# A change to a kernel

A Trainium2 kernel in Tile for eight cores. Each change is traced through the code before it is run; then its result is given, and at the end why.

## The inputs

From the reference program:

~~~python
D_MODEL = 2048
BATCH = 1
SEQ = 256
DEPTH = 2
MIX_WIDTH = D_MODEL
DN_HEADS = 8
DN_HEAD_DIM = 128
DN_WIDTH = DN_HEADS * DN_HEAD_DIM
DN_CHUNK = 64
SHORT_CONV = 4
POOL_WINDOWS = (2, 4, 8, 16)
POOL_GROUPS = len(POOL_WINDOWS)
POOL_WIDTH = MIX_WIDTH - DN_WIDTH
POOL_GROUP_DIM = POOL_WIDTH // POOL_GROUPS
EVEN_IN = 4 * DN_WIDTH + 2 * DN_HEADS + POOL_WIDTH
CONF_WIDTH = D_MODEL
CONF_WIN = 31
D_FF = 4 * D_MODEL
N_EVEN = (DEPTH + 1) // 2
N_ODD = DEPTH // 2
EPS = 1e-6
kernel_name = 'hybrid_deltanet_pool_conformer_trunk'
_drawn_inputs = setup_float32
def setup_float32(seed: int = 0) -> dict:
    key = jax.random.key(0)
    ks = jax.random.split(key, 24)
    f32 = jnp.float32
    def nrm(k, shape, fan_in):
        return jax.random.normal(k, shape, f32) * fan_in ** -0.5
    def gain(k, shape):
        return 1.0 + 0.05 * jax.random.normal(k, shape, f32)
    dt = jnp.exp(jax.random.uniform(ks[9], (N_EVEN, DN_HEADS), f32, math.log(1e-3), math.log(1e-1)))
    return {
        'x': jax.random.normal(ks[0], (BATCH, SEQ, D_MODEL), f32),
        'norm_mix_pre': gain(ks[1], (DEPTH, D_MODEL)),
        'norm_mix_post': gain(ks[2], (DEPTH, D_MODEL)),
        'norm_mlp_pre': gain(ks[3], (DEPTH, D_MODEL)),
        'norm_mlp_post': gain(ks[4], (DEPTH, D_MODEL)),
        'even_w_in': nrm(ks[5], (N_EVEN, D_MODEL, EVEN_IN), D_MODEL),
        'even_conv': nrm(ks[6], (N_EVEN, SHORT_CONV, 3 * DN_WIDTH), SHORT_CONV),
        'even_a_log': jnp.log(jax.random.uniform(ks[8], (N_EVEN, DN_HEADS), f32, 1.0, 16.0)),
        'even_dt_bias': dt + jnp.log(-jnp.expm1(-dt)),
        'even_dn_norm': gain(ks[10], (N_EVEN, DN_HEAD_DIM)),
        'even_pool_w': nrm(ks[11], (N_EVEN, POOL_GROUPS, POOL_GROUP_DIM, POOL_GROUP_DIM), POOL_GROUP_DIM),
        'even_pool_scale': gain(ks[12], (N_EVEN, POOL_WIDTH)),
        'even_w_out': nrm(ks[13], (N_EVEN, MIX_WIDTH, D_MODEL), MIX_WIDTH),
        'odd_w_in': nrm(ks[14], (N_ODD, D_MODEL, 2 * CONF_WIDTH), D_MODEL),
        'odd_dw': nrm(ks[15], (N_ODD, CONF_WIN, CONF_WIDTH), CONF_WIN),
        'odd_dw_b': 0.02 * jax.random.normal(ks[16], (N_ODD, CONF_WIDTH), f32),
        'odd_ln_g': gain(ks[17], (N_ODD, CONF_WIDTH)),
        'odd_ln_b': 0.02 * jax.random.normal(ks[18], (N_ODD, CONF_WIDTH), f32),
        'odd_w_out': nrm(ks[19], (N_ODD, CONF_WIDTH, D_MODEL), CONF_WIDTH),
        'mlp_w_up': nrm(ks[20], (DEPTH, D_MODEL, D_FF), D_MODEL),
        'mlp_w_down': nrm(ks[21], (DEPTH, D_FF, D_MODEL), D_FF),
    }
def setup_float32(seed=0):
    import zlib
    import numpy as np
    out = dict(_drawn_inputs(seed))
    spreads = {}
    factors = {'odd_dw_b': 2.668, 'odd_ln_b': 5.446}
    for name, (base, spread) in spreads.items():
        noise = np.random.default_rng([zlib.crc32(name.encode()), seed]).standard_normal(out[name].shape)
        drawn = base * np.exp(spread * noise) if base else spread * noise
        out[name] = __import__('jax').numpy.asarray(drawn.astype(out[name].dtype))
    for name, factor in factors.items():
        out[name] = (out[name] * factor).astype(out[name].dtype)
    return out
def setup_inputs():
    return {k: jnp.asarray(v).astype(jnp.bfloat16) for k, v in setup_float32(0).items()}
~~~

## The kernel

This version passes the check below. Parts that the changes do not touch are left out, as marked.

~~~python
import numpy as np
import ml_dtypes
from concourse import mybir, bass
A = mybir.ActivationFunctionType
O = mybir.AluOpType
BF = mybir.dt.bfloat16
F32 = mybir.dt.float32
AX = mybir.AxisListType
G8 = [list(range(8))]
ALL = ("core_a", "core_b", "hbm")
PAIR = ("core_a", "core_b")
EPS = 1e-6
D = 2048
def input_shard_spec():
    return {
        "even_pool_w": (None, PAIR, "hbm", None),
        "even_pool_scale": (None, PAIR),
        "odd_dw": (None, None, ALL),
        "odd_dw_b": (None, ALL),
        "odd_ln_g": (None, ALL),
        "odd_ln_b": (None, ALL),
        "odd_w_out": (None, ALL, None),
        "mlp_w_up": (None, None, ALL),
        "mlp_w_down": (None, ALL, None),
    }
def _bf(a):
    return np.ascontiguousarray(a.astype(ml_dtypes.bfloat16))
# ... lines 28 to 54 left out
def kernel(tc, ins, outs):
# ... lines 56 to 62 left out
    V, S, P, T = nc.vector, nc.scalar, nc.gpsimd, nc.tensor
    x, out = ins["x"][0], outs[0][0]
    E = mybir.EngineType
# ... lines 66 to 68 left out
    def wload(dst, src):
        d = nc.sync.dma_start(out=dst, in_=src)
        if len(wdma) >= pace[0]:
            tc.add_manual_dep(d.ins, wdma[-pace[0]].ins.name, mybir.DependencyInfo(mybir.DependencyClass.Sync, mybir.DependencyReason.DATA), reason="pace")
        for g_ in gates:
            tc.add_manual_dep(d.ins, g_.ins.name, mybir.DependencyInfo(mybir.DependencyClass.Sync, mybir.DependencyReason.DATA), reason="pace")
        gates.clear()
        wdma.append(d)
        return d
    from contextlib import ExitStack
    with ExitStack() as es:
# ... lines 80 to 84 left out
        def bank(dt=F32, n=512, tag="mm", bufs=None):
            if tag != "mm":
                bufs = 1
            return pp.tile([128, n], dt, name="ps_" + tag, tag=tag, bufs=bufs) if bufs else pp.tile([128, n], dt, name="ps_" + tag, tag=tag)
        def small(name, n=1, dt=F32):
            return ap.tile([128, n], dt, name=name, tag="sm%d" % n, bufs=12)
        half = cp.tile([128, 8], F32, name="half")
        V.memset(half[:], -0.5)
        epsc = cp.tile([128, 4], F32, name="epsc")
# ... lines 94 to 96 left out
        def powm(dst, src, n=1):
            P.tensor_tensor(out=dst, in0=src, in1=half[:, 0:n], op=O.pow)
        l0 = ExitStack()
        wa = l0.enter_context(tc.sbuf_pool(name="wa", bufs=1))
        ca = cp.tile([128, 256], BF, name="ca")
        nc.sync.dma_start(out=ca[:], in_=ca_d[:, :])
        grow = wa.tile([16, 128], BF, name="grow")
        nc.scalar.dma_start(out=grow[:], in_=ins["norm_mix_pre"][0].rearrange("(k p) -> k p", p=128))
        xh = [ap.tile([128, D], BF, name="xh", tag="send") for _ in range(2)]
# ... lines 106 to 110 left out
        gpre = cp.tile([128, 3, 256], BF, name="gpre")
        gpost = cp.tile([128, 4, 256], BF, name="gpost")
        def gain(eng, dst, k, l):
            eng.dma_start(out=dst, in_=ins[k][l].rearrange("(b c) -> b c", b=8).partition_broadcast(16))
        w_in = ins["even_w_in"][0].rearrange("(k p) f -> p k f", p=128)
        wab = wa.tile([128, 16, 16], BF, name="wab")
        nc.sync.dma_start(out=wab[:], in_=w_in[:, :, 4096:4112])
        wq = [wp.tile([128, 8, 512], BF, name="wq%d" % i, tag="w") for i in range(2)]
        wxo = wp.tile([128, 2, 2048], BF, name="wxo", tag="w")
        wx = wxo[:, 1, :].rearrange("p (k c) -> p k c", k=16)
        def load_q(k0, m):
            wload(wq[k0 // 8][:, :, m * 128:(m + 1) * 128], w_in[:, k0:k0 + 8, bass.ds(pid * 128 + m * 1024, 128)])
        oh = cp.tile([128, 16], F32, name="oh")
# ... lines 124 to 128 left out
        xr = [cp.tile([128, 256], F32, name="xr%d" % h) for h in range(2)]
        xrb = [wa.tile([128, 256], BF, name="xrb%d" % h) for h in range(2)]
        cb = cp.tile([128, cb_np.shape[1]], BF, name="cb")
        wload(cb[:], cb_d[:, :])
        zsel = cb[:, 0:135]
        upper = cb[:, 135:263]
        lev = cb[:, 263:1031].rearrange("p (a s c) -> p a s c", a=2, s=3)
        for h in range(2):
            nc.sync.dma_start(out=xrb[h][:], in_=x[bass.ds(pid * 16 + h * 128, 16), :].rearrange("t (b c) -> (t b) c", b=8))
        for k0 in (0, 8):
            wload(wx[:, k0:k0 + 8, :], w_in[:, k0:k0 + 8, bass.ds(pid * 128 + 4112, 128)])
        for k0 in (0, 8):
            load_q(k0, 2)
        for k0 in (0, 8):
            load_q(k0, 3)
        rows = wa.tile([16, 128], BF, name="rows")
        sel = cp.tile([16, 2], F32, name="sel")
        P.dma_start(out=sel[:], in_=sel_d[bass.ds(pidg, 1), :, :].rearrange("a f c -> f (a c)"))
        for q in (1, 0, 2):
            P.dma_start(out=rows[4 * q:4 * q + 4, :], in_=ins["even_conv"][0][:, bass.ds(pidg * 128 + q * 1024, 128)])
        adt = cp.tile([128, 2, 8], BF, name="adt")
        P.dma_start(out=adt[:, 0, :], in_=ins["even_a_log"][0].partition_broadcast(128))
        P.dma_start(out=adt[:, 1, :], in_=ins["even_dt_bias"][0].partition_broadcast(128))
        ident = ca[:, 0:128]
        ones = cp.tile([128, 128], F32, name="ones")
        V.memset(ones[:], 1.0)
        pq = wa.tile([128, 3, 260], BF, name="pq")
        V.memset(pq[:, :, 0:3], 0.0)
        blk = cp.tile([128, 128], F32, name="blk")
        def exchange(dst, src, pat, kind, stream):
            with tc.collective(replica_groups=G8, shared_outs=[dst], sems=1, stream=stream) as cc:
                inc = cc.remote_dma_broadcast_einops(dst, src, remote_sem=cc.sems[0], **{kind: pat})
                cc.wait_inc(cc.sems[0], inc, acquire=[dst])
        stb = pp.tile([128, 512], F32, name="stb", tag="st", bufs=1)
        def stat(n=1):
            return bank(tag="y")[:, 0:n]
        def warm(us):
            while us > 0:
                T.matmul(stb[:, 0:256], ident, ca[:], start=True, stop=True)
                us -= 0.131
        via = {}
        def gather(h, hb, us=0, after=None):
            fill(us)
            ptr = bank(BF, 1024, "tr")
            for c in range(2):
                T.transpose(ptr[:, c * 128:(c + 1) * 128], hb[:, c * 128:(c + 1) * 128], ident)
            hsn = ap.tile([128, 2, 8, 16], BF, name="hsn", tag="hsn")
            hsns[h] = V.tensor_copy(hsn[:], ptr[:, 0:256].rearrange("p (c t b) -> p c b t", c=2, b=8))
            src = hsn[:].rearrange("p c b t -> p (c b t)")
            if h in via:
                m_, hall, close = via.pop(h)
                m_.send(hall[:], src, "R p f -> S p R f", "repeat")
                if close:
                    m_.close()
            else:
                hall = ap.tile([128, 8, 256], BF, name="hall", tag="hall", bufs=3)
                exchange(hall[:], src, "R p f -> S p R f", "repeat", "h%d" % h)
            if after is not None:
                after()
            hv = hall[:].rearrange("p r (c b t) -> p c b r t", c=2, b=8)
            return lambda k: hv[:, k % 2, k // 2]
        gT = cp.tile([128, 16], F32, name="gT")
        ptr = bank(BF, 1024, "tr")
        T.transpose(ptr[:, 0:16], grow[:], ident[0:16, 0:16])
        V.tensor_scalar(gT[:], ptr[:, 0:16], D ** 0.5, None, O.mult)
        hT = wa.tile([128, 16, 256], BF, name="hT")
        sq4 = small("sq4", 4)
        pts = [None] * 4
        def sq_part(h, c):
            src = xh[h][:, c * 1024:(c + 1) * 1024]
            jx = ap.tile([128, D], BF, name="jx", tag="recv")
            acc = sq4[:, 2 * c + h:2 * c + h + 1]
            if h == 0:
                S.activation(jx[:, 0:1024], src, A.Square, accum_out=acc)
            else:
                V.scalar_tensor_tensor(jx[:, 0:1024], src, 1.0, src, O.mult, O.mult, accum_out=acc)
        sq_part(0, 0)
        for c in range(2):
            for i in (2 * c, 2 * c + 1):
                pts[i] = bank(BF, 1024)
            for h in range(2):
                for k in range(8 * c, 8 * c + 8):
                    T.transpose(pts[k // 4][:, (k % 4) * 256 + h * 128:(k % 4) * 256 + h * 128 + 128], xh[h][:, k * 128:(k + 1) * 128], ident)
            sq_part(1, c)
            for k in range(8 * c, 8 * c + 8):
                src = pts[k // 4][:, (k % 4) * 256:(k % 4) * 256 + 256]
                if k // 4 % 2 == 0:
                    S.activation(hT[:, k, :], src, A.Copy, scale=gT[:, k:k + 1])
                else:
                    V.tensor_scalar(hT[:, k, :], src, gT[:, k:k + 1], None, O.mult)
        identf = cp.tile([128, 128], F32, name="identf")
        sq_part(0, 1)
        rr = small("rr", 2)
        V.scalar_tensor_tensor(rr[:], sq4[:, 0:2], EPS * D, sq4[:, 2:4], O.add, O.add)
        powm(rr[:], rr[:], 2)
        V.tensor_copy(identf[:], ident)
        def hk0(k):
            return hT[:, k, :]
        rowsb = wa.tile([16, 128], BF, name="rowsb")
        nc.scalar.dma_start(out=rowsb[0:1, :], in_=ins["even_dn_norm"][:, :])
# ... lines 229 to 231 left out
        mw = wa.tile([128, 2, 256], BF, name="mw")
        P.dma_start(out=mw[:], in_=mw_d[bass.ds(pidg, 1), :, :].rearrange("a (h p) f -> p (a h) f", p=128))
        pw = wa.tile([128, 256], BF, name="pw")
        P.dma_start(out=pw[:], in_=ins["even_pool_w"][0, 0])
        rows2 = wa.tile([64, 128], BF, name="rows2")
# ... lines 237 to 244 left out
        wo = wp.tile([128, 2, D], BF, name="wo", tag="w")
# ... lines 246 to 249 left out
        def load_mlp(l):
            wu = ins["mlp_w_up"][l].rearrange("(k p) f -> p k f", p=128)
            wd = ins["mlp_w_down"][l].rearrange("(k p) f -> p k f", p=128)
            up = [wp.tile([128, 4, 1024], BF, name="wup", tag="w") for _ in range(4)]
            dn = [wp.tile([128, 2, D], BF, name="wdn", tag="w") for _ in range(4)]
            todo = [(up[k // 4][:, k % 4, :], wu[:, k, :]) for k in range(16)]
            for c in (slice(0, 1024), slice(1024, 2048)):
                todo += [(dn[k // 2][:, k % 2, c], wd[:, k, c]) for k in range(8)]
            def load(n, *after):
                gates.extend(after)
                for _ in range(min(n, len(todo))):
                    wload(*todo.pop(0))
            return up, dn, load
        F, Q, recvs, hsns = [], [], {}, {}
        def fill(us):
            while us > 0 and F:
                try:
                    us -= next(F[0])
                except StopIteration:
                    F.pop(0)
        def drain():
            fill(1e9)
        def run(g):
            for _ in g:
                pass
        def side(n):
            for _ in range(min(n, len(Q))):
                Q.pop(0)()
        vt = cp.tile([128, 24], F32, name="vt")
# ... lines 279 to 281 left out
        dconv = wa.tile([128, 12, 128], BF, name="dconv")
        def mkconv(m, act=False):
            for n in range(4 * m, 4 * m + 4):
                if act:
                    S.activation(dconv[:, n, :], ident, A.Copy, scale=vt[:, n:n + 1])
                    continue
                V.tensor_scalar(dconv[:, n, :], ident, vt[:, n:n + 1], None, O.mult)
        dr = wa.tile([128, 2, 128], F32, name="dr", tag="gb")
# ... lines 290 to 292 left out
        prm = wa.tile([128, 2, 8], F32, name="prm")
# ... lines 294 to 299 left out
        abs_ = wa.tile([16, 256], F32, name="abs_")
        pm = {}
        def proj(m, k):
            if m not in pm:
                pm[m] = bank()
            T.matmul(pm[m][:, 0:256], wq[k // 8][:, k % 8, m * 128:(m + 1) * 128], hk0(k), start=k == 0, stop=k == 15)
# ... lines 306 to 317 left out
        rb = wa.tile([128, 256], F32, name="rb")
        triu = cp.tile([128, 128], F32, name="triu")
# ... lines 320 to 335 left out
        gb = wa.tile([128, 2, 128], F32, name="gb", tag="gb")
# ... lines 337 to 341 left out
        em = wa.tile([128, 2, 2, 128], F32, name="em")
        egc = small("egc", 4)
        eu = wa.tile([128, 2, 128], F32, name="eu")
        qkv = wa.tile([128, 3, 256], BF, name="qkv")
        ktok = wa.tile([128, 3, 2, 128], BF, name="ktok")
# ... lines 347 to 351 left out
        dgs, kqs, at, attn, TU, a2s, vbs, kxs = [], [], [], [], [], [], [], []
        def conv(m):
            pcv[m] = bank()
            for j in range(4):
                T.matmul(pcv[m][:, 0:256], dconv[:, m * 4 + j, :], pq[:, m, j:j + 256], start=j == 0, stop=j == 3)
        def act(m):
            tnh = wa.tile([128, 256], F32, name="tnh", tag="tnh", bufs=2)
            S.activation(tnh[:], pcv[m][:, 0:256], A.Tanh, scale=0.5)
            V.scalar_tensor_tensor(qkv[:, m, :], tnh[:], 1.0, pcv[m][:, 0:256], O.add, O.mult)
        def tok(m):
            ptk = bank(BF, 1024, "tr")
            for h in range(2):
                T.transpose(ptk[:, h * 128:(h + 1) * 128], qkv[:, m, h * 128:(h + 1) * 128], ident)
            V.tensor_copy(ktok[:, m].rearrange("p h c -> p (h c)"), ptk[:, 0:256])
            if m < 2:
                for h in range(2):
                    j1 = wa.tile([128, 128], BF, name="j1", tag="j1", bufs=2)
                    S.activation(j1[:], ptk[:, h * 128:(h + 1) * 128], A.Square, accum_out=ssk[:, 2 * m + h:2 * m + h + 1])
                V.tensor_scalar(rk[:, 2 * m:2 * m + 2], ssk[:, 2 * m:2 * m + 2], 4 * EPS, None, O.add)
                powm(rk[:, 2 * m:2 * m + 2], rk[:, 2 * m:2 * m + 2], 2)
        def q_dg():
            V.tensor_scalar(qgs[:], rk[:, 1:2], egc[:, 1:2], 128.0 ** -0.5, O.mult, O.mult)
            for h in range(2):
                V.tensor_scalar(dgs[h][:, 2, :], ident, rk[:, h:h + 1], 128.0 ** -0.5, O.mult, O.mult)
            V.tensor_scalar(dgs[1][:, 3, :], ident, qgs[:], None, O.mult)
        def q_part():
            pk = bank(tag="y")
            for h, cs in ((0, slice(0, 128)), (1, slice(128, 384))):
                n = 1 + h
                T.matmul(pk[:, cs], ktok[:, 0, h, :], dgs[h][:, 2:2 + n, :].rearrange("p a f -> p (a f)"), start=True, stop=True)
                S.activation(kqs[h][:, 2:2 + n, :].rearrange("p a f -> p (a f)"), pk[:, cs], A.Copy)
        def q_part2():
            pkk = bank(tag="y")
            for h in range(2):
                T.matmul(pkk[:, h * 128:(h + 1) * 128], kqs[h][:, 0, :], kqs[h][:, 2, :], start=True, stop=True)
            atn = wa.tile([128, 2, 128], BF, name="atn")
            V.tensor_tensor(out=atn[:].rearrange("p h f -> p (h f)"), in0=pkk[:, 0:256], in1=eu[:].rearrange("p h f -> p (h f)"), op=O.mult)
            attn.extend([atn[:, 0, :], atn[:, 1, :]])
        def k_exp(h):
            kx = wa.tile([128, 128], BF, name="kx", tag="kx", bufs=2)
            if h == 0:
                V.tensor_scalar(kx[:], ktok[:, 1, 0, :], rk[:, 2:3], egc[:, 2:3], O.mult, O.mult)
            else:
                V.tensor_scalar(kx[:], ktok[:, 1, 1, :], bk[:, 1:2], egc[:, 1:2], O.mult, O.mult)
            kxs.append(kx)
        def v_beta(h):
            vb = wa.tile([128, 128], BF, name="vb", tag="vb", bufs=2)
            V.tensor_scalar(vb[:], ktok[:, 2, h, :], beta[:, h:h + 1], 0.5, O.mult, O.mult)
            vbs.append(vb)
        pZ = [None]
        def projx(k):
            if k == 0:
                pZ[0] = bank()
            T.matmul(pZ[0][:, 0:256], wx[:, k, :], hk0(k), start=k == 0, stop=k == 15)
        def projz(k):
            if k == 0:
                pZ.append(bank())
            T.matmul(pZ[1][:, 0:256], wq[k // 8][:, k % 8, 384:512], hk0(k), start=k == 0, stop=k == 15)
        xp = wa.tile([128, 2, 128], BF, name="xp")
        xpf = wa.tile([128, 256], BF, name="xpf")
        pooled = wa.tile([128, 256], BF, name="pooled")
        oy = wa.tile([128, 3, 256], BF, name="oy")
        def pj(f, lo, hi):
            for k in range(lo, hi):
                f(k)
                yield 0.131
        def gen_rest():
            pq0, pv0 = (lambda k: proj(0, k)), (lambda k: proj(2, k))
            yield from pj(pq0, 0, 16)
            V.tensor_tensor(out=pq[:, 0, 3:259], in0=pm[0][:, 0:256], in1=rb[:], op=O.mult)
# ... lines 422 to 451 left out
            ppool = bank(tag="y")
            T.matmul(ppool[:, 0:256], xp[:, 0, :], mw[:, 0, :], start=True, stop=False)
            T.matmul(ppool[:, 128:256], xp[:, 1, :], mw[:, 1, 128:256], start=False, stop=True)
            S.activation(pooled[:], ppool[:, 0:256], A.Copy)
            yield 0.2
# ... lines 457 to 470 left out
        def evac(h, dst, src):
            if h == 0:
                return S.activation(dst, src, A.Copy)
            return V.tensor_copy(dst, src)
        F.append(gen_rest())
        fill(0.5)
        ptr = bank(BF, 1024, "tr")
        T.transpose(ptr[:, 0:9], rowsb[0:9, :], ident[0:9, 0:9])
# ... lines 479 to 482 left out
        V.tensor_copy(vt[:, 12:21], ptr[:, 0:9])
        fill(1.0)
        tok(1)
        mkconv(2, True)
# ... lines 487 to 493 left out
        def mkem(h):
            V.tensor_scalar(em[:, h, 0, :], pgr[:, h * 128:(h + 1) * 128], gc[:, h:h + 1], 0.0, O.subtract, O.min)
            V.tensor_scalar(em[:, h, 1, :], pgr[:, h * 128:(h + 1) * 128], gc[:, h:h + 1], 0.0, O.subtract, O.max)
            S.activation(em[:, h, 0, :], em[:, h, 0, :], A.Exp)
            S.activation(em[:, h, 1, :], em[:, h, 1, :], A.Exp, scale=-1.0)
        mkem(0)
        fill(1.0)
        V.tensor_tensor(out=bk[:], in0=rk[:, 2:4], in1=beta[:], op=O.mult)
        for h in range(2):
            dg = wa.tile([128, 4, 128], BF, name="dg", tag="dg", bufs=2)
            V.tensor_scalar(dg[:, 0, :], ident, rk[:, 2 + h:3 + h], None, O.mult)
            V.tensor_scalar(dg[:, 1, :], ident, bk[:, h:h + 1], None, O.mult)
            dgs.append(dg)
        for h in range(2):
            dg = dgs[h]
            pk = bank()
            T.matmul(pk[:, 0:256], ktok[:, 1, h, :], dg[:, 0:2, :].rearrange("p a f -> p (a f)"), start=True, stop=True)
            kq = wa.tile([128, 4, 128], BF, name="kq", tag="kq", bufs=2)
            evac(h, kq[:, 0:2, :].rearrange("p a f -> p (a f)"), pk[:, 0:256])
            kqs.append(kq)
            if h == 0:
                mkem(1)
        S.activation(egc[:, 0:2], gc[:, 0:2], A.Exp)
        S.activation(egc[:, 2:3], gc[:, 0:1], A.Exp, scale=-1.0, bias=gc[:, 2:3])
        fill(0.5)
        for h in range(2):
            kq = kqs[h]
# ... lines 521 to 523 left out
            a2 = wa.tile([128, 2, 128], BF, name="a2", tag="a2", bufs=2)
            V.tensor_tensor(out=a2[:].rearrange("p a f -> p (a f)"), in0=pkk[:, 0:256], in1=em[:, h].rearrange("p a f -> p (a f)"), op=O.mult)
            a2s.append(a2)
            lm = wa.tile([128, 2, 3, 128], BF, name="lm", tag="lm", bufs=2)
            V.tensor_tensor(out=lm[:, :, 0, :], in0=lev[:, :, 0, :], in1=a2[:], op=O.mult)
            tu = wa.tile([128, 2, 128], BF, name="tu", tag="tu", bufs=4)
            V.tensor_tensor(out=tu[:], in0=ident.unsqueeze(1).broadcast_to([128, 2, 128]), in1=lm[:, ::-1, 0, :], op=O.add)
            V.tensor_tensor(out=lm[:, :, 1, :], in0=lev[:, :, 1, :], in1=a2[:], op=O.mult)
            at.append(lm)
            TU.append(tu)
        for h in range(2):
            P.tensor_tensor(out=at[h][:, :, 2, :], in0=lev[:, :, 2, :], in1=a2s[h][:], op=O.mult)
        P.tensor_tensor(out=eu[:], in0=em[:, :, 0, :], in1=upper.unsqueeze(1).broadcast_to([128, 2, 128]), op=O.mult)
        fill(0.8)
        hops = [0]
        def hop():
            hops[0] += 1
            fill(0.6)
        for s in (1, 2):
            X, X2, Z, XV = [None] * 2, [None] * 2, [None] * 2, [None] * 2
            for h in range(2):
# ... lines 545 to 549 left out
                X[h] = wa.tile([128, 2, 128], BF, name="X", tag="X", bufs=2)
                evac(h, X[h][:].rearrange("p a f -> p (a f)"), p1[:, 0:256])
            hop()
            for h in range(2):
# ... lines 554 to 557 left out
                T.matmul(p1[:, 128:256], x_, xt_, start=True, stop=True)
                T.matmul(p1[:, 256:384], ident, Tm, start=True, stop=False)
                T.matmul(p1[:, 256:384], xt_, Tm, start=False, stop=True)
                X2[h] = wa.tile([128, 3, 128], BF, name="X2", tag="X2", bufs=2)
                evac(h, X2[h][:].rearrange("p a f -> p (a f)"), p1[:, 0:384])
            hop()
            for h in range(2):
                x2, x2t, z = X2[h][:, 0, :], X2[h][:, 1, :], X2[h][:, 2, :]
                p1 = bank()
                T.matmul(p1[:, 0:128], x2, x2t, start=True, stop=True)
                T.matmul(p1[:, 128:256], ident, z, start=True, stop=False)
                T.matmul(p1[:, 128:256], x2t, z, start=False, stop=True)
                XV[h] = wa.tile([128, 2, 128], BF, name="XV", tag="XV", bufs=2)
                evac(h, XV[h][:].rearrange("p a f -> p (a f)"), p1[:, 0:256])
            hop()
            for h in range(2):
                x4t, vv = XV[h][:, 0, :], XV[h][:, 1, :]
                p1 = bank()
                T.matmul(p1[:, 128:256], vv, ident, start=True, stop=False)
                T.matmul(p1[:, 128:256], vv, x4t, start=False, stop=True)
                tu = wa.tile([128, 2, 128], BF, name="tu", tag="tu", bufs=4)
                if s == 1:
                    T.matmul(p1[:, 0:128], ident, vv, start=True, stop=False)
                    T.matmul(p1[:, 0:128], x4t, vv, start=False, stop=True)
                    evac(h, tu[:].rearrange("p a f -> p (a f)"), p1[:, 0:256])
                else:
# ... lines 584 to 591 left out
        def w_pool(h):
            wps[h] = []
            for n in range(4):
                wps[h].append(bank())
                for c in range(2):
                    T.matmul(wps[h][n][:], oy[:, 1 + c, h * 128:(h + 1) * 128], wo[:, c, n * 512:(n + 1) * 512], start=c == 0, stop=False)
                    yield 0.263
        class Multi:
            def __init__(self, stream, outs, n):
                self.cx = tc.collective(replica_groups=G8, shared_outs=outs, sems=n, stream=stream)
                self.cc = self.cx.__enter__()
                self.n, self.pend = 0, []
            def send(self, dst, src, pat, kind, prio=1):
                sem = self.cc.sems[self.n]
                self.pend.append((sem, self.cc.remote_dma_broadcast_einops(dst, src, remote_sem=sem, **{kind: pat}), dst, prio))
                self.n += 1
            def a2a(self, recv, send, c0, c1):
                self.send(recv[:, c0:c1], send[:, c0:c1], "R (S p) f -> S (R p) f", "rearrange")
            def wait(self):
                for sem, inc, dst, _ in sorted(self.pend, key=lambda q: q[3]):
                    self.cc.wait_inc(sem, inc, acquire=[dst])
                self.pend.clear()
            def close(self):
                self.wait()
                self.cx.__exit__(None, None, None)
        def new_recv():
            return ap.tile([128, D], BF, name="recv", tag="recv")
        def new_hall():
            return ap.tile([128, 8, 256], BF, name="hall", tag="hall", bufs=3)
        def w_fin(h):
            send = ap.tile([128, D], BF, name="send", tag="send")
            for n in range(4):
                T.matmul(wps[h][n][:], oy[:, 0, h * 128:(h + 1) * 128], wo0[:, n * 512:(n + 1) * 512], start=False, stop=True)
                sent[h] = evac(n % 2, send[:, n * 512:(n + 1) * 512], wps[h][n][:])
                if n % 2:
                    mx.a2a(recvs[h], send, n * 512 - 512, n * 512 + 512)
            if h == 0:
                mx.wait()
        def o_norm(po):
            osq = wa.tile([128, 128], BF, name="osq", tag="osq", bufs=2)
            sso = small("sso")
            S.activation(osq[:], po, A.Square, accum_out=sso[:])
            otk = wa.tile([128, 128], BF, name="otk", tag="otk", bufs=2)
            S.activation(otk[:], po, A.Copy)
            vo = small("vo")
            V.tensor_scalar(vo[:], sso[:], 128 * EPS, None, O.add)
            powm(vo[:], vo[:])
            return otk, vo
        def mkdo(vo):
            if id(vo) in dos:
                return dos[id(vo)]
            do = wa.tile([128, 128], BF, name="do", tag="do", bufs=2)
            V.tensor_scalar(do[:], ident, vo[:], 128.0 ** 0.5, O.mult, O.mult)
            dos[id(vo)] = do
            return do
        dos = {}
        def o_diag(h, otk, vo):
            hs = slice(h * 128, (h + 1) * 128)
            do = mkdo(vo)
            pt = bank(tag="y")
            T.matmul(pt[:, 0:128], otk[:], do[:], start=True, stop=True)
            V.tensor_tensor(out=oy[:, 0, hs], in0=pt[:, 0:128], in1=zg[:, hs], op=O.mult)
        pa = bank()
        T.matmul(pa[:, 0:128], U0, vbs[0][:], start=True, stop=True)
        vn0 = wa.tile([128, 128], BF, name="vn0")
# ... lines 657 to 659 left out
        wTn = wa.tile([128, 128], BF, name="wTn")
        S.activation(wTn[:], pb[:, 0:128], A.Copy, scale=-1.0)
        zt = wa.tile([128, 256], F32, name="zt", tag="tnh", bufs=2)
        zs = wa.tile([128, 256], F32, name="zs", tag="gb")
        F.append(w_pool(0))
        V.tensor_tensor(out=zs[:], in0=pZ[1][:, 0:256], in1=rb[:], op=O.mult)
        S.activation(zt[:], zs[:], A.Tanh, scale=0.5)
        zg = wa.tile([128, 256], F32, name="zg")
        T.matmul(pa[:, 128:256], kxs[0][:], vn0[:], start=True, stop=True)
        st = wa.tile([128, 128], BF, name="st")
# ... lines 670 to 673 left out
        on0 = o_norm(pa[:, 256:384])
        fill(0.5)
        T.matmul(pb[:, 128:256], U1, vbs[1][:], start=True, stop=False)
        T.matmul(pb[:, 128:256], wTn[:], st[:], start=False, stop=True)
        vn1 = wa.tile([128, 128], BF, name="vn1")
        V.tensor_copy(vn1[:], pb[:, 128:256])
        mkdo(on0[1])
        S.activation(blk[:], ca[:, 128:256], A.Copy, scale=1.0 / D)
        fill(0.5)
        T.matmul(pb[:, 256:384], kqs[1][:, 3, :], st[:], start=True, stop=False)
        T.matmul(pb[:, 256:384], attn[1], vn1[:], start=False, stop=True)
        on1 = o_norm(pb[:, 256:384])
        def token_major(h, lhs, rhs_of, ks, split=False, acts=(1, 3), parts=(2, 4)):
            own = split is True
            send = ap.tile([128, D], BF, name="send", tag="send")
            for n in range(4):
                ps = bank()
                if own and n == 1:
                    recvs[h] = new_recv()
                    split = Multi("h%d" % h, [recvs[h][:]], len(parts))
                for i, k in enumerate(ks):
                    T.matmul(ps[:], lhs(k), rhs_of(k)[:, n * 512:(n + 1) * 512], start=i == 0, stop=i == len(ks) - 1)
                    yield 0.263
                if n in acts:
                    sent[h] = S.activation(send[:, n * 512:(n + 1) * 512], ps[:], A.Copy)
                else:
                    V.tensor_copy(send[:, n * 512:(n + 1) * 512], ps[:])
                    side(8)
                if split and n + 1 in parts:
                    split.a2a(recvs[h], send, max([0] + [512 * q for q in parts if q <= n]), n * 512 + 512)
            if split:
                if own:
                    split.close()
                return
            if not pair:
                recv = new_recv()
                exchange(recv[:], send[:], "R (S p) f -> S (R p) f", "rearrange", "h%d" % h)
            else:
                m_, recv = pair.pop(0)
                m_.a2a(recv, send, 0, D)
                m_.wait()
            recvs[h] = recv
        ys, pair = {}, []
        def sum_parts(h, r2=None):
            sum_mm(h)
            sum_sq(h, r2)
        def sum_mm(h, mid=None):
            recv = recvs[h]
            y = bank()
            for j in range(8):
                if j == 6 and mid:
                    mid()
                T.matmul(y[:, 0:256], zsel[:, 7 - j:135 - j], recv[:, j * 256:(j + 1) * 256], start=j == 0, stop=j == 7)
            ys[h] = y
        def sum_sq(h, r2=None):
            y = ys[h]
            jk = ap.tile([128, 256], BF, name="jk", tag="jk")
            ss = small("ss", 4)
            S.activation(jk[:], y[:, 0:256], A.Square, accum_out=ss[:, 0:1], **({} if r2 is None else {'scale': r2[0]}))
            ys[h] = y, ss
        pres = {}
        def norm_pre(h, gi, r2):
            if h not in ys:
                sum_parts(h, r2)
            y, ss = ys.pop(h)
            t = ap.tile([128, 256], F32, name="t", tag="yt")
            V.tensor_tensor(out=t[:], in0=y[:, 0:256], in1=gpost[:, gi, :], op=O.mult)
            if gi == 1:
                jf = ap.tile([128, 256], BF, name="jf", tag="jf", bufs=1)
                V.scalar_tensor_tensor(jf[:], t[:], 2.0, xr[h][:], O.mult, O.mult, accum_out=ss[:, 1:2])
                jk = ap.tile([128, 256], BF, name="jk", tag="jk")
                S.activation(jk[:], t[:], A.Square, accum_out=ss[:, 2:3])
            pres[h] = t, ss, norm_tg(t, gi) if gi == 1 else None
        def norm_tg(t, gi):
            tg = ap.tile([128, 256], F32, name="tg", tag="tg")
            V.tensor_tensor(out=tg[:], in0=t[:], in1=gpre[:, gi, :], op=O.mult)
            return tg
        def reduce_norm(h, gi, r2, mid=None, dst=None, us=1.2, hook=None):
            nst = 3 if gi == 1 else 1
            if h not in pres:
                norm_pre(h, gi, r2)
            t, ss, tg = pres.pop(h)
            fill(1.7 if gi == 1 else 0.5)
            pst = bank(tag="y")
            T.matmul(pst[:, 0:nst], blk[:], ss[:, 0:nst], start=True, stop=True)
            rs = small("rs")
            v = small("v", 4)
            V.tensor_tensor(out=v[:, 0:nst], in0=pst[:, 0:nst], in1=epsc[:, 0:nst], op=O.add)
            powm(rs[:], v[:, 0:1])
            if r2 is not None:
                P.tensor_tensor(out=rs[:], in0=rs[:], in1=r2[0], op=O.mult)
            if mid is not None:
                mid()
            if gi < 3:
                tg = norm_tg(t, gi) if tg is None else tg
                xg = ap.tile([128, 256], F32, name="xg", tag="xg")
                V.tensor_tensor(out=xg[:], in0=xr[h][:], in1=gpre[:, gi, :], op=O.mult)
            if gi == 1:
                qa = small("qa")
                V.scalar_tensor_tensor(qa[:], v[:, 2:3], rs[:], v[:, 1:2], O.mult, O.add)
                v2 = small("v2")
                V.scalar_tensor_tensor(v2[:], qa[:], rs[:], r2[1], O.mult, O.add)
                rn = small("rn")
                V.tensor_scalar(v2[:], v2[:], EPS, None, O.max)
                powm(rn[:], v2[:])
            def update():
                V.scalar_tensor_tensor((dst or xr[h])[:], t[:], rs[:], xr[h][:], O.mult, O.add)
            if gi == 3:
                update()
                return None
            hb = ap.tile([128, 256], BF, name="hb", tag="hb")
            if gi == 1:
                V.scalar_tensor_tensor(tg[:], tg[:], rs[:], xg[:], O.mult, O.add)
                V.tensor_scalar(hb[:], tg[:], rn[:], None, O.mult)
            else:
                V.scalar_tensor_tensor(hb[:], tg[:], rs[:], xg[:], O.mult, O.add)
            if hook is None:
                return gather(h, hb, us, update)
            hk_ = gather(h, hb, us, hook)
            update()
            return hk_
        def mlp_stat(h):
            jk = ap.tile([128, 256], BF, name="jk", tag="jk")
            ss = small("ss")
            S.activation(jk[:], xr[h][:], A.Square, accum_out=ss[:])
            pst = stat()
            T.matmul(pst, blk[:], ss[:], start=True, stop=True)
            vx = ap.tile([128, 2], F32, name="vx", tag="vx", bufs=4)
            V.tensor_scalar(vx[:, 1:2], pst, EPS, None, O.add)
            V.reciprocal(vx[:, 0:1], vx[:, 1:2])
            return vx[:, 0:1], vx[:, 1:2]
        def mlp_up(hk, up, uT):
            for b in range(2):
                ps = bank()
                for m in range(4):
                    mm = 4 * b + m
                    for k in range(16):
                        T.matmul(ps[:, m * 128:(m + 1) * 128], up[k // 4][:, k % 4, mm * 128:(mm + 1) * 128], hk(k), start=k == 0, stop=k == 15)
                        yield 0.066
                for q in range(2):
                    ms = slice(q * 256, q * 256 + 256)
                    rl = ap.tile([128, 256], F32, name="rl", tag="rl")
                    S.activation(rl[:], ps[:, ms], A.Relu)
                    V.tensor_tensor(out=uT[:, 4 * b + 2 * q:4 * b + 2 * q + 2, :].rearrange("p a f -> p (a f)"), in0=rl[:], in1=rl[:], op=O.mult)
                side(8)
        def mlp(h, hk, up, dn, split=False, **kw):
            uT = ap.tile([128, 8, 128], BF, name="uT", tag="uT")
            yield from mlp_up(hk, up, uT)
            yield from token_major(h, lambda k: uT[:, k, :], lambda k: dn[k // 2][:, k % 2, :], range(8), split, **kw)
        drain()
        recvs[0], recvs[1], hl_ = new_recv(), new_recv(), new_hall()
        mx = Multi("h0", [recvs[0][:], recvs[1][:], hl_[:]], 5)
        via[0] = mx, hl_, True
        o_diag(0, *on0)
        w_fin(0)
        load0(4, sent[0])
        F.append(w_pool(1))
        fill(0.6)
        o_diag(1, *on1)
        drain()
# ... lines 834 to 838 left out
        dwt = cp.tile([128, 62], F32, name="dwt")
        T.transpose(ptr[:, 0:62], rows2[0:62, :], ident[0:62, 0:62])
        V.tensor_scalar(dwt[:], ptr[:, 0:62], 0.5, None, O.mult)
        l0.close()
        wb = es.enter_context(tc.sbuf_pool(name="wb", bufs=1, reuse_waits="tile"))
        wi = wb.tile([128, 16, 512], BF, name="wi")
        w_odd = ins["odd_w_in"][0].rearrange("(k p) f -> p k f", p=128)
        wo2 = wb.tile([128, 2, D], BF, name="wo2")
        ddw = wb.tile([128, 62, 128], BF, name="ddw")
        uu = wb.tile([128, 2, 288], BF, name="uu")
        hk, r2 = [None] * 2, [None] * 2
        hk[0] = reduce_norm(0, 0, None, lambda: warm(1.6), us=0)
        load0(4, hsns[0])
        r2[0] = mlp_stat(0)
        warm(0.8)
        hk[1] = reduce_norm(1, 0, None, lambda: F.append(mlp(0, hk[0], up, dn, True)))
        fill(1.0)
        r2[1] = mlp_stat(1)
        load0(10, hsns[1])
        pace[0] = 2
        for e in range(2):
            for q in range(4):
                wload(wi[:, 4 * q:4 * q + 4, e * 256:(e + 1) * 256], w_odd[:, 4 * q:4 * q + 4, bass.ds(pid * 256 + e * 2048, 256)])
        for e in range(2):
            for q in range(2):
                wload(wo2[:, e, q * 1024:(q + 1) * 1024], ins["odd_w_out"][0][e * 128:(e + 1) * 128, q * 1024:(q + 1) * 1024])
        V.memset(uu[:, :, 0:30], 0.0)
        lnh = cp.tile([128, 6], F32, name="lnh")
        V.tensor_scalar(lnh[:, 0:4], vt[:, 15:19], 0.5, None, O.mult)
        V.tensor_scalar(lnh[:, 4:6], vt[:, 15:17], -0.5, None, O.mult)
        for n in range(62):
            if n % 2:
                Q.append(lambda n=n: S.activation(ddw[:, n, :], ident, A.Copy, scale=dwt[:, n:n + 1]))
            else:
                Q.append(lambda n=n: V.tensor_scalar(ddw[:, n, :], ident, dwt[:, n:n + 1], None, O.mult))
        side(16)
        drain()
        F.append(mlp(1, hk[1], up, dn, True))
        fill(3.3)
        hk[0] = reduce_norm(0, 1, r2[0], us=3.4)
        def odd_in(h, hk):
            gate = bank()
            th = ap.tile([128, 256], F32, name="th", tag="th", bufs=1)
            for m in (2, 3, 0, 1):
                ps = gate[:, m * 128 - 256:m * 128 - 128] if m > 1 else bank()[:, 0:128]
                for k in range(16):
                    T.matmul(ps, wi[:, k, m * 128:(m + 1) * 128], hk(k), start=k == 0, stop=k == 15)
                    yield 0.066
                if m == 3:
                    S.activation(th[:], gate[:, 0:256], A.Tanh, scale=0.5)
                if m < 2:
                    V.scalar_tensor_tensor(uu[:, m, 30 + h * 128:158 + h * 128], th[:, m * 128:(m + 1) * 128], 1.0, ps, O.add, O.mult)
        def new_sta():
            return ap.tile([128, 8, 2], F32, name="sta", tag="sta")
        def odd_conv(h, m_, sta):
            pc = bank()
            for e in range(2):
                for j in range(31):
                    T.matmul(pc[:, e * 128:(e + 1) * 128], ddw[:, 2 * j + e, :], uu[:, e, h * 128 + j:h * 128 + j + 128], start=j == 0, stop=j == 30)
                    yield
            cv = ap.tile([128, 2, 128], F32, name="cv", tag="cv")
            sq = ap.tile([128, 2, 128], F32, name="sq", tag="sq", bufs=1)
            for e in range(2):
                S.activation(cv[:, e, :], pc[:, e * 128:(e + 1) * 128], A.Identity, bias=vt[:, 19 + e:20 + e])
                S.activation(sq[:, e, :], pc[:, e * 128:(e + 1) * 128], A.Square, bias=vt[:, 19 + e:20 + e])
            yield
            fill(0.4)
            pst = stat(2)
            for n, src in enumerate((cv, sq)):
                for e in range(2):
                    T.matmul(pst[:, n:n + 1], src[:, e, :], ones[:, 0:1], start=e == 0, stop=e == 1)
            sts = ap.tile([128, 2], F32, name="sts", tag="sts")
            stsi[h] = V.scalar_tensor_tensor(sts[:], pst, 1.0 / D, epsc[:, 2:4], O.mult, O.add)
            m_.send(sta[:], sts[:], "R p f -> S p R f", "repeat", 0)
            for e in range(2):
                V.tensor_scalar(cv[:, e, :], cv[:, e, :], lnh[:, e:e + 1], None, O.mult)
            lnin[h] = cv, sta
        lnin, stsi = {}, {}
        def adv(g, n=99):
            for _ in range(n):
                if next(g, 1):
                    return
        def odd_ln(h, cv, sta, mid=None):
            tot = small("tot", 2)
            V.tensor_reduce(tot[:], sta[:].rearrange("p r s -> p s r"), AX.X, O.add)
            va = small("va")
            V.scalar_tensor_tensor(va[:], tot[:, 0:1], tot[:, 0:1], tot[:, 1:2], O.mult, O.subtract)
            V.tensor_scalar(va[:], va[:], -1.0, EPS, O.mult, O.max)
            rl_ = small("rl_", 2)
            powm(rl_[:, 0:1], va[:])
            V.tensor_tensor(out=rl_[:, 1:2], in0=rl_[:, 0:1], in1=tot[:, 0:1], op=O.mult)
            dd = ap.tile([128, 2, 128], F32, name="dd", tag="dd", bufs=1)
            for n in range(2):
                V.tensor_scalar(dd[:, n, :], identf[:], rl_[:, n:n + 1], None, O.mult)
            if mid is not None:
                mid()
            prb = bank()
            T.matmul(prb[:, 0:256], ones[:], dd[:].rearrange("p a f -> p (a f)"), start=True, stop=True)
            V.tensor_tensor(out=cv[:], in0=cv[:], in1=prb[:, 0:128].unsqueeze(1).broadcast_to([128, 2, 128]), op=O.mult)
            ul = ap.tile([128, 2, 128], BF, name="ul", tag="ul")
            th = ap.tile([128, 2, 128], F32, name="th2", tag="th", bufs=1)
            for e in range(2):
                V.scalar_tensor_tensor(cv[:, e, :], prb[:, 128:256], lnh[:, 4 + e:5 + e], cv[:, e, :], O.mult, O.add)
                S.activation(th[:, e, :], cv[:, e, :], A.Tanh, bias=lnh[:, 2 + e:3 + e])
            for e in range(2):
                V.tensor_scalar(cv[:, e, :], cv[:, e, :], lnh[:, 2 + e:3 + e], None, O.add)
            V.scalar_tensor_tensor(ul[:], th[:], 1.0, cv[:], O.add, O.mult)
            return ul
        def odd_out(h, ul, split=False):
            return token_major(h, lambda k: ul[:, k, :], lambda k: wo2[:, k, :], range(2), split, (1, 3) if h else (1, 2, 3))
        def finish(h):
            hb = ap.tile([128, 256], BF, name="ob", tag="hb")
            if h:
                sum_mm(h, lambda: warm(1.2))
                sum_sq(h, r2[h])
            reduce_norm(h, 3, r2[h], dst=hb)
            fin = ap.tile([128, 8, 256], BF, name="fin", tag="hall", bufs=3)
            dst = out[h * 128:(h + 1) * 128, :].rearrange("(r t) (b c) -> r (t b) c", t=16, b=8).rearrange("r p c -> p r c")
            if h == 0:
                exchange(fin[:], hb[:], "R p f -> S p R f", "repeat", "h%d" % h)
                nc.sync.dma_start(out=dst, in_=fin[:])
                return
            with tc.collective(replica_groups=G8, shared_outs=[fin[:]], sems=2, stream="h1") as cc:
                incs = [cc.remote_dma_broadcast_einops(fin[q:q + 64], hb[q:q + 64, :], remote_sem=cc.sems[q // 64], repeat="R p f -> S p R f") for q in (0, 64)]
                for q in (0, 64):
                    cc.wait_inc(cc.sems[q // 64], incs[q // 64], acquire=[fin[q:q + 64]])
            for q in (0, 64):
                nc.sync.dma_start(out=dst[q:q + 64], in_=fin[q:q + 64])
        up1, dn1, load1 = load_mlp(1)
        pace[0] = 3
        load1(5, hsns[0])
        drain()
        load1(9, sent[1])
        hl_, sta = new_hall(), new_sta()
        mA = Multi("h1", [hl_[:], sta[:]], 2)
        via[1] = mA, hl_, False
        oi = odd_in(0, hk[0])
        adv(oi, 36)
        norm_pre(1, 1, r2[1])
        run(oi)
        cg = odd_conv(0, mA, sta)
        adv(cg, 28)
        hk[1] = reduce_norm(1, 1, r2[1], lambda: adv(cg, 34), us=0, hook=lambda: adv(cg, 1))
        adv(cg)
        load1(8, stsi[0])
        mA.close()
        F.append(odd_in(1, hk[1]))
        warm(1.2)
        u0 = odd_ln(0, *lnin[0], mid=lambda: fill(2.0))
        drain()
        run(odd_out(0, u0, True))
        load1(4, sent[0])
        hl_, sta = new_hall(), new_sta()
        mB = Multi("h0", [hl_[:], sta[:]], 2)
        via[0] = mB, hl_, False
        cg = odd_conv(1, mB, sta)
        adv(cg, 40)
        norm_pre(0, 2, None)
        adv(cg, 8)
        hk[0] = reduce_norm(0, 2, None, lambda: adv(cg, 14), us=0)
        warm(1.3)
        adv(cg)
        load1(6, stsi[1])
        mB.close()
        warm(0.8)
        F.append(mlp(0, hk[0], up1, dn1))
        u1 = odd_ln(1, *lnin[1], mid=lambda: fill(2.0))
        fill(3.2)
        run(odd_out(1, u1, True))
        fill(3.3)
        r2[0] = mlp_stat(0)
        hk[1] = reduce_norm(1, 2, None, us=2.3)
        fill(1.0)
        r2[1] = mlp_stat(1)
        drain()
        F.append(mlp(1, hk[1], up1, dn1, True, parts=(2, 3, 4)))
        fill(3.3)
        finish(0)
        drain()
        finish(1)
~~~

## The check

Each version is built for the chip and then run in the instruction-level simulator with its race detector on. The run must end, and the outputs must be finite and agree with the reference within bounds. A version can fail by a data race, a semaphore race, a deadlock, NaN or inf, wrong values, a read of memory that it has not written, or a refusal by the build. The simulator fills memory that was never written with NaN and refuses most reads of bytes that still belong to an earlier tile. Tile gives a tile its slot at its first write; tiles of one tag take their slots in the order in which the code first writes them, while other ready work may be reordered; a deadlock over slots is found when the kernel is built. The race detector takes semaphore waits and drains, with what follows from them, as order. Queue order serves between TensorE's matmuls and transposes, except in the row-tile case below; on another engine it does not order a compute instruction's write after an earlier compute instruction's read, whatever the distance. It also counts as data races, when nothing orders them, two engines on one PSUM bank and 32-partition quadrant, reads included; two matmuls from different row tiles of one tiling mode into one bank and quadrant; and two Pool instructions in which different Q7 cores both read or both write the same 16 partitions, the cores being counted from each operand's start partition. A wait on an engine's compute instruction covers its earlier compute instructions. Most reads of SBUF or PSUM bytes last written under another tensor's name are refused, padding included.

## Change 1, to the kernel above

~~~diff
--- before.py
+++ after.py
@@ -172,6 +172,8 @@
             ptr = bank(BF, 1024, "tr")
             for c in range(2):
                 T.transpose(ptr[:, c * 128:(c + 1) * 128], hb[:, c * 128:(c + 1) * 128], ident)
+            if after is not None:
+                after()
             hsn = ap.tile([128, 2, 8, 16], BF, name="hsn", tag="hsn")
             hsns[h] = V.tensor_copy(hsn[:], ptr[:, 0:256].rearrange("p (c t b) -> p c b t", c=2, b=8))
             src = hsn[:].rearrange("p c b t -> p (c b t)")
@@ -183,8 +185,6 @@
             else:
                 hall = ap.tile([128, 8, 256], BF, name="hall", tag="hall", bufs=3)
                 exchange(hall[:], src, "R p f -> S p R f", "repeat", "h%d" % h)
-            if after is not None:
-                after()
             hv = hall[:].rearrange("p r (c b t) -> p c b r t", c=2, b=8)
             return lambda k: hv[:, k % 2, k // 2]
         gT = cp.tile([128, 16], F32, name="gT")
@@ -902,14 +902,13 @@
                 S.activation(cv[:, e, :], pc[:, e * 128:(e + 1) * 128], A.Identity, bias=vt[:, 19 + e:20 + e])
                 S.activation(sq[:, e, :], pc[:, e * 128:(e + 1) * 128], A.Square, bias=vt[:, 19 + e:20 + e])
             yield
-            fill(0.4)
             pst = stat(2)
             for n, src in enumerate((cv, sq)):
                 for e in range(2):
                     T.matmul(pst[:, n:n + 1], src[:, e, :], ones[:, 0:1], start=e == 0, stop=e == 1)
             sts = ap.tile([128, 2], F32, name="sts", tag="sts")
             stsi[h] = V.scalar_tensor_tensor(sts[:], pst, 1.0 / D, epsc[:, 2:4], O.mult, O.add)
-            m_.send(sta[:], sts[:], "R p f -> S p R f", "repeat", 0)
+            m_[0].send(sta[:], sts[:], "R p f -> S p R f", "repeat", 0)
             for e in range(2):
                 V.tensor_scalar(cv[:, e, :], cv[:, e, :], lnh[:, e:e + 1], None, O.mult)
             lnin[h] = cv, sta
@@ -964,6 +963,9 @@
                     cc.wait_inc(cc.sems[q // 64], incs[q // 64], acquire=[fin[q:q + 64]])
             for q in (0, 64):
                 nc.sync.dma_start(out=dst[q:q + 64], in_=fin[q:q + 64])
+        def step(g, n):
+            for _ in range(n):
+                next(g)
         up1, dn1, load1 = load_mlp(1)
         pace[0] = 3
         load1(5, hsns[0])
@@ -973,33 +975,36 @@
         mA = Multi("h1", [hl_[:], sta[:]], 2)
         via[1] = mA, hl_, False
         oi = odd_in(0, hk[0])
-        adv(oi, 36)
+        step(oi, 39)
+        sum_mm(1)
+        step(oi, 14)
+        sum_sq(1, r2[1])
         norm_pre(1, 1, r2[1])
         run(oi)
-        cg = odd_conv(0, mA, sta)
-        adv(cg, 28)
-        hk[1] = reduce_norm(1, 1, r2[1], lambda: adv(cg, 34), us=0, hook=lambda: adv(cg, 1))
-        adv(cg)
+        cg = odd_conv(0, [mA], sta)
+        adv(cg, 9)
+        hk[1] = reduce_norm(1, 1, r2[1], lambda: adv(cg, 42), us=0, hook=lambda: adv(cg))
         load1(8, stsi[0])
         mA.close()
-        F.append(odd_in(1, hk[1]))
-        warm(1.2)
-        u0 = odd_ln(0, *lnin[0], mid=lambda: fill(2.0))
+        oi = odd_in(1, hk[1])
+        F.append(oi)
+        u0 = odd_ln(0, *lnin[0], mid=lambda: fill(2.9))
         drain()
+        mB, sta = [], new_sta()
+        cg = odd_conv(1, mB, sta)
+        adv(cg, 24)
         run(odd_out(0, u0, True))
         load1(4, sent[0])
-        hl_, sta = new_hall(), new_sta()
-        mB = Multi("h0", [hl_[:], sta[:]], 2)
-        via[0] = mB, hl_, False
-        cg = odd_conv(1, mB, sta)
-        adv(cg, 40)
+        hl_ = new_hall()
+        mB.append(Multi("h0", [hl_[:], sta[:]], 2))
+        via[0] = mB[0], hl_, False
+        adv(cg, 39)
         norm_pre(0, 2, None)
-        adv(cg, 8)
-        hk[0] = reduce_norm(0, 2, None, lambda: adv(cg, 14), us=0)
-        warm(1.3)
         adv(cg)
         load1(6, stsi[1])
-        mB.close()
+        hk[0] = reduce_norm(0, 2, None, lambda: warm(1.3), us=0)
+        warm(1.3)
+        mB[0].close()
         warm(0.8)
         F.append(mlp(0, hk[0], up1, dn1))
         u1 = odd_ln(1, *lnin[1], mid=lambda: fill(2.0))
~~~

### Trace

1. Hunks in order.
 - `gather`: `after()` moves from behind the send to between the transposes (bank `tr`) and the `hsn` copy.
 - `odd_conv`: `fill(0.4)` goes, and `m_` becomes a list read as `m_[0]` when the `sta` send is traced.
 - `step(g, n)` is new: a plain `next` loop.
 - Half 1 before its second norm: `adv(oi, 36)` becomes `step(oi, 39)`, `sum_mm(1)`, `step(oi, 14)`, `sum_sq`. It touches tags `mm`, `th`, `jk`, `sm4`.
 - First conv: 9 + 42 + rest, with the rest run in the hook.
 - `odd_in(1)`/`odd_ln(0)`: `warm(1.2)` goes, `fill(2.0)` becomes 2.9. Tag `th` (bufs=1), banks `mm`.
 - Second conv: 24 trips before `odd_out(0)`, 39 after, rest before the norm. `mB` is a list filled later, and `sta` is created earlier.

2. `after()` in `gather`. Two kinds of callable arrive.
 - With no hook it is `update`, a VectorE write of `xr[h]` from `t`, `rs` and `xr[h]`. `xg` was read from `xr` before that, and `hb` is already written. Neither `ptr` nor `hsn` is touched, and Tile derives the read/write edges.
 - With a hook, `update()` still runs after `gather` returns. Nothing else in the gather read what `after` writes, so the move closes.

3. The hook `adv(cg)` for half 0. `odd_conv` yields None 62 times in the matmul loop and once after the activations: 63 trips. `next(g, 1)` is falsy at each, so 9 + 42 = 51, and `adv(cg)` does matmuls 52 to 62, the activations, the statistics and the send, then stops.
 - Does the hook need the live `tr` bank? It uses `pc` (tag `mm`) and `stat(2)` (tag `y`, one buffer). The earlier `y` tile is `pst` of `reduce_norm`, whose only reader is `V.tensor_tensor(out=v[:, 0:nst], in0=pst...)`, already traced. No cycle.
 - `stsi[0]` is set in the hook, before `load1(8, stsi[0])`.

4. Semaphores of `mA`. The order of sends is reversed: `sta` takes `sems[0]`, `hall` takes `sems[1]`. Each `pend` entry carries its own semaphore and increment, two semaphores were requested, and `wait` sorts by priority and waits for both. All cores trace the same program, so indices agree. For `mB` it is likewise `sta` first, then `hall`. No semaphore is shared.

5. `step(oi, 39)`. `odd_in` has 4 × 16 = 64 yields, each 0.066, so plain `next` cannot run out at 39 + 14 = 53. (The old `adv` returned at the first truthy yield, so it moved one trip.)
 - Trips 1–32 fill `gate` (m = 2, 3); trip 33 first issues the tanh into `th`, then starts `ps` for m = 0; 39 is inside m = 0.
 - `sum_mm(1)` takes a bank for `y`; `recvs[1]` was set and its Multi closed in the earlier `drain()`.
 - Trip 49 issues the first `uu` write and takes the m = 1 bank. Banks in use are `y`, one `ps`, and `gate` until the tanh. `wps` already holds four `mm` banks at once, so the slots suffice.
 - `sum_sq` replaces `ys[1]` by the pair, and `norm_pre` tests `if h not in ys` and pops two values. Shapes agree.

6. `uu` for both convs. Conv 0 reads columns j to j+127, at most 157; columns 0–29 come from the memset and 30–157 from `odd_in(0)`, completed by `run(oi)`. Conv 1 reads 128 to 285; `odd_in(1)` writes 158–285 and `drain()` precedes `adv(cg, 24)`. Every byte has a writer traced before its read.

7. Tag `th`, bufs=1, is the place that needs care. `fill(2.9)` runs 44 trips (44 × 0.066 = 2.904). The old 2.0 ran 31, short of the tanh. Now trip 33 writes `odd_in(1)`'s `th` inside `odd_ln(0)`'s `mid`, and its readers, the two `uu` writes, are traced only in `drain()`. Between them `odd_ln` first writes `th2` in the same single slot.
 - Can this cycle? `th2` waits for `th`'s two readers. They need matmuls 45–64, which need `wi`, `hk[1]` and an `mm` bank for m = 1.
 - That bank is first written after `prb`. `prb` needs `dd`, which needs only `tot`, `va` and `rl_`, all before `th2`. `prb`'s readers are the `cv` multiply and the two `cv` updates; none reads `th2`.
 - The `uu` writes share no tile with `odd_ln`. So `th` can be released without `th2`, provided VectorE's later `uu` writes are placed ahead of the `ul` operation waiting on `th2`.
 - Tracing is complete before scheduling, and ready work other than same-tag first writes may be reordered, so that placement is open. On ScalarE the blocked `th2` tanh has nothing behind it that `th`'s readers need. The dependency graph is acyclic.

8. `pc` of conv 1 across `odd_out(0)`. After 24 trips the group e = 0 is open in its own bank; `token_major` takes other `mm` banks. The Trainium skill's PSUM page states that a `first_mm` matmul clears only its own 2 KiB bank over the quadrants written, so `odd_out`'s starts do not touch `pc`. Group e = 0 ends at trip 31 before e = 1 starts in that bank. `odd_out`'s four banks are evacuated without needing `pc`, so no slot wait closes on itself.

9. `mB` as an empty list. `m_[0]` is read only past trip 63. 24 + 39 = 63 stops at the yield after the activations; the append comes before that `adv`, and the send happens in the later `adv(cg)`. `sta` is the same object in `Multi` and `send`, with no write before the collective. `odd_out(0)`'s own `h0` Multi closes before `mB` opens on `h0`, and `mA` on `h1` is closed too.

10. Rest of half 0. `norm_pre(0, 2)` reads `recvs[0]` after the close. `stat(2)` then `reduce_norm`'s `pst` use `y` one after the other. `cv` and `sq` of conv 1 are first written after `odd_ln(0)` traced its last use. The load counts 5 + 9 + 8 + 4 + 6 = 32 equal `todo`'s length, and each gate (`stsi[1]` included) exists when used.

11. Removed lines. `warm(1.2)` only wrote `stb`, and `fill(0.4)` met an empty `F` in both convs, so no wait goes with either.

12. Weighing: no order, value or ownership is lost in the printed lines. The riskiest new access is `th2` against `odd_in(1)`'s `th` in one slot, closed by the `uu` writes depending on nothing after `th2`. The slot count of default-buffer tags is left out, but their lifetimes hardly grow. The forecast is a pass, with a slot deadlock at build as the main remaining risk.

Verdict before the run: it passes the check (chance of passing: 77 in 100).

### Result

The version deadlocked.

~~~text
concourse.bass_interp.DeadlockException: Deadlock detected!
Tile th2_1754 (needed by I-1756, InstActivation from kernel.py::941) is waiting for a slot of tag 'th' of pool 'ap' (bufs=1); all of that tag's slots are held by th_1703.
If the tiles on a line above must be live at the same time, raise bufs= for their tag or give some of them another tag.
Core 0, ins I-1758, InstActivation from kernel.py::941 deadlocked waiting for instruction I-1756, InstActivation from kernel.py::941 to start in instruction I-1758
Core 0, ins I-1759, InstTensorScalarPtr from kernel.py::943 deadlocked waiting for instruction I-1756, InstActivation from kernel.py::941 to complete in instruction I-1759
Core 0, ins I-1760, InstTensorScalarPtr from kernel.py::943 deadlocked waiting for instruction I-1758, InstActivation from kernel.py::941 to complete in instruction I-1760
Core 0, ins I-1760, InstTensorScalarPtr from kernel.py::943 deadlocked waiting for instruction I-1759, InstTensorScalarPtr from kernel.py::943 to start in instruction I-1760
Core 0, ins I-1761, InstTensorScalarPtr from kernel.py::944 deadlocked waiting for instruction I-1756, InstActivation from kernel.py::941 to complete in instruction I-1761
Core 0, ins I-1761, InstTensorScalarPtr from kernel.py::944 deadlocked waiting for instruction I-1758, InstActivation from kernel.py::941 to complete in instruction I-1761
Core 0, ins I-1761, InstTensorScalarPtr from kernel.py::944 deadlocked waiting for instruction I-1760, InstTensorScalarPtr from kernel.py::943 to complete in instruction I-1761
Core 0, ins I-1761, InstTensorScalarPtr from kernel.py::944 deadlocked waiting for instruction I-1759, InstTensorScalarPtr from kernel.py::943 to complete in instruction I-1761
Core 0, ins I-1766, InstTensorScalarPtr from kernel.py::890 deadlocked waiting for instruction I-1761, InstTensorScalarPtr from kernel.py::944 to start in instruction I-1766
Core 0, ins I-1784, InstTensorScalarPtr from /
~~~

## Trying a fix

Step 7 names the pair but wrongly rules the wait out. th2_1754 needs the slot of th_1703, the `th` of `odd_in(1)`. `fill(2.9)` runs 44 trips, so the tanh of trip 33 is traced inside `mid`, while both readers of `th`, the `uu` writes, come only in `drain()`. I-1756 is the `th2` tanh and waits for that slot; I-1761, the VectorE write of `ul`, waits for I-1756; I-1766, line 890, a `uu` write after the four matmuls of trips 45 to 48, waits for I-1761 to start. VectorE's order thus closes the cycle. The message is cut at I-1784. `fill(2.9)` set it off. `th2` needs a slot that `th` does not hold. Tag `rl` has slots of the same 256 F32 values and keeps the longer fill; a second `th` buffer would cost space in `ap`.

~~~diff
--- before.py
+++ after.py
@@ -936,5 +936,5 @@
             V.tensor_tensor(out=cv[:], in0=cv[:], in1=prb[:, 0:128].unsqueeze(1).broadcast_to([128, 2, 128]), op=O.mult)
             ul = ap.tile([128, 2, 128], BF, name="ul", tag="ul")
-            th = ap.tile([128, 2, 128], F32, name="th2", tag="th", bufs=1)
+            th = ap.tile([128, 2, 128], F32, name="th2", tag="rl")
             for e in range(2):
                 V.scalar_tensor_tensor(cv[:, e, :], prb[:, 128:256], lnh[:, 4 + e:5 + e], cv[:, e, :], O.mult, O.add)
~~~

`th2` now waits only for earlier `rl` tiles, whose VectorE readers are traced right after them. In `odd_ln(1)` the `fill(2.0)` runs 31 of the 64 trips before `mlp_up` writes its first `rl`, so no `rl` is open there either. The tag's size and buffer count stay, hence no new space. The remaining risk is a second slot wait among banks or `cv` tiles that the first deadlock hid; the printed lifetimes show none. Chance of passing: 88 in 100.

The patched version passed the check.

The run confirms that separate slots for `th` and `th2` end the deadlock; it does not test each hunk alone, and the patched version was not run on a chip. The patch cures the fault for the check. All of change 1 stays, `fill(2.9)` included; `th2` now shares the slots of `rl` with `mlp_up`. Another place, not run here, is `fill(2.1)`, which would stop after 32 trips, before the tanh, and trace 12 fewer matmuls inside `mid`.

## Why change 1 failed

The deciding rule comes from the code and the message: with bufs=1, on an engine whose order `tc.manual_schedule` fixes, every reader of the old tile must stand ahead of anything that waits for the next tile on the reader's engine. No tile joins the `ul` operation to the `uu` writes, so that edge is VectorE's own order. In the kernel before the change `fill(2.0)` ran 31 trips, short of the tanh, so `th2` came first and `th` followed.

On a chip. The build stops while the instructions are being ordered, so no program exists and nothing reaches a chip.

The trace in hindsight. Step 7 went wrong. It found the tag, the 44 trips and the readers left for `drain()`, and even wrote the condition "provided VectorE's later `uu` writes are placed ahead of the `ul` operation waiting on `th2`". It then let possible reordering stand for that placement and concluded "The dependency graph is acyclic". Data edges alone are not the whole graph: where `tc.manual_schedule` fixes an engine's instruction order, as it does VectorE's here, that order adds an edge from the `ul` operation to the `uu` writes placed after it.

The printed order would have shown the danger: `V.scalar_tensor_tensor(ul[:], th[:], 1.0, cv[:], O.add, O.mult)` is traced before `drain()`, and the first `uu` write needs 48 matmuls of `odd_in(1)`, of which only 44 are issued in `mid`. Step 12 repeated the error by closing the risk with the missing data edge, though it kept a slot deadlock as the main remaining risk. The patched version leaves that order of tracing as it is and passes once the two tiles no longer share a slot. The counts in steps 3, 5, 9 and 10 hold on recount.

To carry over. When a change advances a generator so that it writes a bufs=1 tile earlier, check that all that tile's readers are traced before the next tile of the tag is first written; otherwise, where `tc.manual_schedule` fixes the engine's order, add that order to the data edges before calling the graph free of cycles.
